# A change to a kernel

A Trainium2 kernel in Tile. Each change is traced through the code before it is run; then its result is given, and at the end why.

## The inputs

From the reference program:

~~~python
D_MODEL = 4096
BATCH = 1
SEQ = 256
DEPTH = 1
HEAD_DIM = 64
MIX_WIDTH = D_MODEL
RWKV_WIDTH = 3 * D_MODEL // 8
FOX_WIDTH = 3 * D_MODEL // 8
MEM_WIDTH = D_MODEL // 4
RWKV_HEADS = RWKV_WIDTH // HEAD_DIM
FOX_HEADS = FOX_WIDTH // HEAD_DIM
MEM_HEADS = 4
MEM_HEAD_DIM = MEM_WIDTH // MEM_HEADS
N_MEM = 256
DECAY_LORA = 128
ICLR_LORA = 128
Q_BLOCK = 128
RMS_EPS = 1e-6
GN_EPS = 64e-5
RWKV_SHIFT_SPLITS = [RWKV_WIDTH, RWKV_WIDTH, RWKV_WIDTH, DECAY_LORA, ICLR_LORA]
RWKV_SHIFT_WIDTH = 3 * RWKV_WIDTH + DECAY_LORA + ICLR_LORA
REST_SPLITS = [RWKV_WIDTH, FOX_WIDTH, FOX_WIDTH, FOX_WIDTH, FOX_HEADS, FOX_WIDTH, MEM_WIDTH, MEM_WIDTH]
REST_WIDTH = RWKV_WIDTH + 4 * FOX_WIDTH + FOX_HEADS + 2 * MEM_WIDTH
IN_WIDTH = RWKV_SHIFT_WIDTH + REST_WIDTH
kernel_name = "hymba_rwkv7_fox_memxattn_layer"
_first_inputs = setup_inputs
_narrow_inputs = setup_inputs
~~~

The reference program's inputs, by name, type and shape:

~~~text
x: float32 [1, 256, 4096]
mem: float32 [1, 256, 4096]
g_pre: float32 [1, 4096]
w_in: float32 [1, 4096, 14616]
mu_rwkv: float32 [1, 4864]
w0: float32 [1, 1536]
w_decay_up: float32 [1, 128, 1536]
a0: float32 [1, 1536]
w_iclr_up: float32 [1, 128, 1536]
k_k: float32 [1, 1536]
k_a: float32 [1, 1536]
r_k: float32 [1, 24, 64]
ln_x_w: float32 [1, 1536]
ln_x_b: float32 [1, 1536]
b_f: float32 [1, 24]
g_mem: float32 [1, 4096]
w_mem_kv: float32 [1, 4096, 2048]
w_out: float32 [1, 4096, 4096]
g_post: float32 [1, 4096]
~~~

## The kernel

This version passes the check below.

~~~python
from contextlib import ExitStack
import numpy as np
import concourse.bass as bass
import concourse.tile as tile
from concourse import mybir
F32 = mybir.dt.float32
F32R = mybir.dt.float32r
AF = mybir.ActivationFunctionType
ALU = mybir.AluOpType
AX = mybir.AxisListType
PSUM = bass.MemoryType.PSUM
P = 128
T = 256
D = 4096
KT = D // P
HD = 64
NH = 24
NPAIR = NH // 2
WID = NH * HD
CH = 64
NCH = T // CH
RMS_EPS = 1e-6
GN_EPS = 64e-5
DECAY_C = float(np.exp(-0.5))
NEG = -3.0e38
O_R, O_K, O_V, O_WL, O_AL = 0, 1536, 3072, 4608, 4736
O_GR, O_FQ, O_FK, O_FV, O_FL, O_GF, O_MQ, O_GM = (
    4864, 6400, 7936, 9472, 11008, 11032, 12568, 13592)
def _tiles_order():
    t = [("mem", 128 * i) for i in range(8)]
    for h in range(4):
        t += [("in", O_MQ + 256 * h + 128 * j) for j in range(2)]
        t += [("in", O_GM + 256 * h + 128 * j) for j in range(2)]
    t += [("in", O_WL), ("in", O_AL)]
    for g in range(6):
        for o in (O_R, O_K, O_V, O_GR):
            t += [("in", o + 256 * g + 128 * j) for j in range(2)]
        for p in (2 * g, 2 * g + 1):
            t += [("in", o + 128 * p) for o in (O_FQ, O_FK, O_GF)]
    return t
W_TILES = _tiles_order()
W_INDEX = {k: i for i, k in enumerate(W_TILES)}
Y_ORDER = list(range(24, 32)) + list(range(0, 24))
C_ID, C_MASK, C_CAUS, C_BLK, C_TRI, C_X0, C_ONE, C_SEL, C_END = 0, 128, 256, 384, 512, 640, 896, 1024, 1048
def _constants():
    c = np.zeros((P, C_END), np.float32)
    i = np.arange(P)
    c[:, C_ID:C_ID + P] = np.eye(P)
    s, t = (i % CH)[:, None], np.arange(CH)[None, :]
    c[:, C_MASK:C_MASK + CH] = s < t
    c[:, C_MASK + CH:C_MASK + 2 * CH] = s <= t
    c[:, C_CAUS:C_CAUS + P] = np.where(i[None, :] <= i[:, None], 0.0, NEG)
    c[:, C_BLK:C_BLK + P] = (i[:, None] // HD) == (i[None, :] // HD)
    c[:, C_TRI:C_TRI + P] = i[:, None] <= i[None, :]
    dup = (i % 32) // 8
    x0 = np.zeros((P, 32, 8), np.float32)
    for d in range(4):
        for k in range(8):
            x0[dup == d, d * 8 + k, k] = 1.0
    c[:, C_X0:C_X0 + 256] = x0.reshape(P, 256)
    c[:, C_ONE:C_ONE + P] = 1.0
    for k in range(NH):
        c[k, C_SEL + k] = c[NH + k, C_SEL + k] = 1.0
    return c
_PCOLS = [("g_pre", 32), ("g_mem", 32), ("mu_rwkv", 38), ("w0", 12), ("a0", 12), ("k_k", 12),
          ("k_a", 12), ("r_k", 12), ("ln_x_w", 12), ("ln_x_b", 12)]
P_OFF = {}
_o = 0
for _n, _w in _PCOLS:
    P_OFF[_n] = _o
    _o += _w
P_END = _o
def pack(inputs):
    f = {k: np.ascontiguousarray(v) for k, v in inputs.items()}
    w_in = f["w_in"].reshape(D, -1)
    w_mem = f["w_mem_kv"].reshape(D, -1)
    w_out = f["w_out"].reshape(D, D)
    x = f["x"].reshape(T, D)
    mem = f["mem"].reshape(T, D)
    wT = np.empty((len(W_TILES), P, KT, P), np.float32)
    for i, (src, off) in enumerate(W_TILES):
        w = w_in if src == "in" else w_mem
        wT[i] = w[:, off:off + P].reshape(KT, P, P).transpose(1, 0, 2)
    wN = np.empty((2, P, KT, 512), np.float32)
    for i in range(2):
        wN[i] = w_mem[:, 1024 + 512 * i:1536 + 512 * i].reshape(KT, P, 512).transpose(1, 0, 2)
    wV = np.empty((6, P, KT, 256), np.float32)
    for i in range(6):
        wV[i] = w_in[:, O_FV + 256 * i:O_FV + 256 * i + 256].reshape(KT, P, 256).transpose(1, 0, 2)
    wO = np.empty((8, P, KT, 512), np.float32)
    wo = w_out.reshape(KT, P, D)[Y_ORDER]
    for i in range(8):
        wO[i] = wo[:, :, 512 * i:512 * i + 512].transpose(1, 0, 2)
    wL = np.ascontiguousarray(w_in[:, O_FL:O_FL + NH].reshape(KT, P, NH).transpose(1, 0, 2))
    lora = np.stack([f["w_decay_up"].reshape(P, 6, 256), f["w_iclr_up"].reshape(P, 6, 256)], axis=2)
    par = np.concatenate([f[n].reshape(w, P).T for n, w in _PCOLS], axis=1)
    return {
        "x": x, "mem": mem,
        "xT": np.ascontiguousarray(x.T.reshape(KT, P, T).transpose(1, 0, 2)),
        "memT": np.ascontiguousarray(mem.T.reshape(KT, P, T).transpose(1, 0, 2)),
        "wT": wT, "wN": wN, "wV": wV, "wO": wO, "wL": wL,
        "lora": np.ascontiguousarray(lora),
        "par": np.ascontiguousarray(par),
        "b_f": f["b_f"].reshape(1, NH),
        "g_post": f["g_post"].reshape(1, D),
        "cst": _constants(),
    }
def f32(ap):
    return ap.bitcast(F32)
class Layer:
    def __init__(self, tc, a, ctx, dbg=None):
        self.tc, self.nc, self.a, self.dbg = tc, tc.nc, a, dbg or {}
        pool = lambda **k: ctx.enter_context(tc.tile_pool(**k))
        self.cp = pool(name="cp", bufs=1)
        self.wp = pool(name="wp", bufs=3)
        self.p4 = pool(name="p4", bufs=16)
        dr = pool(name="dr", bufs=1, space=bass.MemoryType.DRAM)
        self.ydram = [dr.tile([P, 4, T], F32, name=f"yd{i}") for i in range(8)]
        self.ncum = dr.tile([NH, T], F32, name="ncum")
        self.pj = pool(name="pj", bufs=4, space=PSUM)
        self.bg = pool(name="bg", bufs=4, space=PSUM)
    def slot(self, name, dt=F32):
        return self.p4.tile([P, 4, T], dt, tag="p4", name=name)
    def psb(self, name):
        return self.bg.tile([P, 512], F32, tag="bg", name=name)
    def setup(self):
        nc, cp = self.nc, self.cp
        self.cst = cp.tile([P, C_END], F32, name="cst")
        self.par = cp.tile([P, P_END], F32, name="par")
        self.eps = cp.tile([P, 2], F32, name="eps")
        nc.vector.memset(self.eps[:, 0:1], RMS_EPS)
        nc.vector.memset(self.eps[:, 1:2], GN_EPS)
        self.ident = self.cst[:, C_ID:C_ID + P]
        self.blk = self.cst[:, C_BLK:C_BLK + P]
        self.ones = self.cst[:, C_ONE:C_ONE + P]
    def prm(self, name, i, rows=slice(0, P)):
        o = P_OFF[name] + i
        return self.par[rows, o:o + 1]
    def wsplit(self, src, shape, name):
        nc = self.nc
        raw = self.wp.tile(shape, F32, tag="raw", name=f"raw{name}", bufs=4)
        nc.sync.dma_start(raw, src)
        wh = self.wp.tile(shape, F32R, tag="wh", name=f"wh{name}")
        wl = self.wp.tile(shape, F32R, tag="wl", name=f"wl{name}")
        nc.scalar.activation(wh, raw, AF.Copy)
        nc.vector.tensor_tensor(wl, raw, f32(wh), ALU.subtract)
        return wh, wl
    def proj_t(self, key, xs, name):
        nc = self.nc
        i = W_INDEX[key]
        ps = self.pj.tile([P, 512], F32, tag="pj", name=f"pj{name}")
        o = ps[:, 0:T]
        for j in range(4):
            with self.tc.high_priority(offset=self.ahead):
                wh, wl = self.wsplit(self.a["wT"][i, :, 8 * j:8 * j + 8, :], [P, 8, P], f"{name}_{j}")
            for k in range(8):
                kt = 8 * j + k
                xh, xl = (s[kt // 4][:, kt % 4, :] for s in xs)
                nc.tensor.matmul(o, wh[:, k, :], xh, start=(kt == 0), stop=False)
                nc.tensor.matmul(o, wh[:, k, :], xl, start=False, stop=False)
                nc.tensor.matmul(o, wl[:, k, :], xh, start=False, stop=(kt == KT - 1))
        return o
    def proj_n(self, src, xs, name):
        nc = self.nc
        nco = src.shape[2]
        kc = 1024 // nco
        ps = [self.pj.tile([P, 512], F32, tag="pj", name=f"pn{name}_{t}")[:, 0:nco] for t in range(2)]
        for j in range(KT // kc):
            with self.tc.high_priority(offset=self.ahead):
                wh, wl = self.wsplit(src[:, kc * j:kc * j + kc, :], [P, kc, nco], f"n{name}_{j}")
            for k in range(kc):
                kt = kc * j + k
                for t in range(2):
                    xh, xl = (s[kt // 4][:, kt % 4, P * t:P * t + P] for s in xs)
                    nc.tensor.matmul(ps[t], xh, wh[:, k, :], start=(kt == 0), stop=False)
                    nc.tensor.matmul(ps[t], xh, wl[:, k, :], start=False, stop=False)
                    nc.tensor.matmul(ps[t], xl, wh[:, k, :], start=False, stop=(kt == KT - 1))
        return ps
    def rstd_of(self, src, pool, name):
        nc = self.nc
        ss = self.cp.tile([P, 2, 4], F32, name=f"ss{name}")
        for t in range(2):
            for q in range(4):
                st = pool.tile([P, 1024], F32, tag="xraw", name=f"nat{name}{t}{q}", bufs=3)
                nc.sync.dma_start(st, src[P * t:P * t + P, 1024 * q:1024 * q + 1024])
                nc.scalar.activation(st, st, AF.Square, accum_out=ss[:, t, q:q + 1])
        r = self.cp.tile([P, 2], F32, name=f"r{name}")
        nc.vector.tensor_reduce(r, ss, AX.X, ALU.add)
        nc.scalar.activation(r, r, AF.Sqrt, bias=self.eps[:, 0:1], scale=1.0 / D)
        nc.vector.reciprocal(r, r)
        dg = pool.tile([P, T], F32, tag="dg", name=f"dg{name}", bufs=1)
        for t in range(2):
            nc.vector.tensor_scalar(dg[:, P * t:P * t + P], self.ident, r[:, t:t + 1], None, ALU.mult)
        ps = self.psb(f"rb{name}")
        nc.tensor.matmul(ps[:, 0:T], self.ones, dg, start=True, stop=True)
        rb = pool.tile([P, T], F32, tag="rb", name=f"rb{name}", bufs=2)
        nc.scalar.activation(rb, ps[:, 0:T], AF.Copy)
        return r, rb
    def put_y(self, kt, y, g, pool):
        yt = pool.tile([P, T], F32, tag="yt", name=f"yt{kt}", bufs=2)
        self.nc.vector.tensor_tensor(yt, y, g, ALU.mult)
        self.nc.sync.dma_start(self.ydram[kt // 4][:, kt % 4, :], yt)
    def mem_phase(self):
        nc, tc, a = self.nc, self.tc, self.a
        with tc.tile_pool(name="pm", bufs=2) as pm:
            mh = [self.slot(f"mh{i}", F32R) for i in range(8)]
            ml = [pm.tile([P, 4, T], F32R, tag="ml", name=f"ml{i}", bufs=8) for i in range(8)]
            def split(i, src, g, h, l, rb):
                raw = pm.tile([P, 4, T], F32, tag="xraw", name=f"{g}raw{i}", bufs=3)
                nc.sync.dma_start(raw, src[:, 4 * i:4 * i + 4, :])
                for k in range(4):
                    sc = self.prm(g, 4 * i + k)
                    if rb is None:
                        nc.scalar.activation(h[:, k, :], raw[:, k, :], AF.Copy, scale=sc)
                        nc.vector.scalar_tensor_tensor(l[:, k, :], raw[:, k, :], sc, f32(h[:, k, :]),
                                                       ALU.mult, ALU.subtract)
                    else:
                        nc.vector.scalar_tensor_tensor(raw[:, k, :], raw[:, k, :], sc, rb,
                                                       ALU.mult, ALU.mult)
                        nc.scalar.activation(h[:, k, :], raw[:, k, :], AF.Copy)
                        nc.vector.tensor_tensor(l[:, k, :], raw[:, k, :], f32(h[:, k, :]), ALU.subtract)
            nc.sync.dma_start(self.par, a["par"])
            for i in range(8):
                split(i, a["memT"], "g_mem", mh[i], ml[i], None)
            nc.sync.dma_start(self.cst, a["cst"])
            ms = (mh, ml)
            rm, rmb = self.rstd_of(a["mem"], pm, "m")
            mk = [pm.tile([P, 4, T], F32, name=f"mk{i}", bufs=1) for i in range(2)]
            mv = [pm.tile([P, 4, T], F32, name=f"mv{i}", bufs=1) for i in range(2)]
            for i in range(2):
                ps = self.proj_n(a["wN"][i], ms, f"mv{i}")
                for t in range(2):
                    o = mv[t].rearrange("p a b -> p (a b)")[:, 512 * i:512 * i + 512]
                    nc.scalar.activation(o, ps[t], AF.Copy, scale=rm[:, t:t + 1])
            rx, rxb = self.rstd_of(a["x"], pm, "x")
            xh, xl = [], []
            self.xs = (xh, xl)
            def x_piece(i):
                xh.append(self.slot(f"xh{i}", F32R))
                xl.append(self.slot(f"xl{i}", F32R))
                split(i, a["xT"], "g_pre", xh[i], xl[i], rxb)
            for i in range(8):
                ps = self.proj_t(("mem", 128 * i), ms, f"mk{i}")
                nc.vector.tensor_tensor(mk[i // 4][:, i % 4, :], ps, rmb, ALU.mult)
                if i % 2 == 1:
                    x_piece(i // 2)
            for i in range(4, 8):
                x_piece(i)
            self.cum = self.forget_gates(pm)
            for h in range(4):
                q = pm.tile([P, 2, T], F32, tag="q", name=f"mq{h}", bufs=2)
                g = pm.tile([P, 2, T], F32, tag="g", name=f"mg{h}", bufs=2)
                for j in range(2):
                    ps = self.proj_t(("in", O_MQ + 256 * h + 128 * j), self.xs, f"mq{h}{j}")
                    nc.scalar.activation(q[:, j, :], ps, AF.Copy, scale=1.0 / 16.0)
                for j in range(2):
                    ps = self.proj_t(("in", O_GM + 256 * h + 128 * j), self.xs, f"gm{h}{j}")
                    nc.scalar.activation(g[:, j, :], ps, AF.Silu)
                sp = self.psb(f"ms{h}")
                sv = sp.rearrange("p (t m) -> p t m", t=2)
                for t in range(2):
                    for j in range(2):
                        c = 2 * h + j
                        nc.tensor.matmul(sv[:, t, :], q[:, j, P * t:P * t + P], mk[c // 4][:, c % 4, :],
                                         start=(j == 0), stop=(j == 1))
                nm = pm.tile([P, 2], F32, tag="nm", name=f"nm{h}")
                nc.vector.tensor_reduce(nm, sv, AX.X, ALU.max, negate=True)
                pr = pm.tile([P, 2, T], F32, tag="pr", name=f"pr{h}", bufs=1)
                sm = pm.tile([P, 2], F32, tag="sm", name=f"sm{h}")
                for t in range(2):
                    nc.scalar.activation(pr[:, t, :], sv[:, t, :], AF.Exp, bias=nm[:, t:t + 1],
                                         accum_out=sm[:, t:t + 1])
                nc.vector.reciprocal(sm, sm)
                for t in range(2):
                    nc.vector.tensor_scalar(pr[:, t, :], pr[:, t, :], sm[:, t:t + 1], None, ALU.mult)
                tp = self.psb(f"mt{h}")
                tv = tp.rearrange("p (m t) -> p m t", m=2)
                for t in range(2):
                    for m in range(2):
                        nc.tensor.transpose(tv[:, m, P * t:P * t + P], pr[:, t, P * m:P * m + P], self.ident)
                pt = pm.tile([P, 2, T], F32, tag="pt", name=f"pt{h}", bufs=1)
                nc.scalar.activation(pt, tv, AF.Copy)
                op = self.psb(f"mo{h}")
                ov = op.rearrange("p (d t) -> p d t", d=2)
                for d in range(2):
                    for m in range(2):
                        c = 256 * h + 128 * d
                        nc.tensor.matmul(ov[:, d, :], mv[m].rearrange("p a b -> p (a b)")[:, c:c + P],
                                         pt[:, m, :], start=(m == 0), stop=(m == 1))
                for d in range(2):
                    self.put_y(2 * h + d, ov[:, d, :], g[:, d, :], pm)
    def shift_mix(self, ps, mu, out, pr, name):
        nc = self.nc
        pt = pr.tile([P, T + 1], F32, tag="pt", name=f"pt{name}", bufs=2)
        nc.gpsimd.memset(pt[:, 0:1], 0.0)
        nc.scalar.activation(pt[:, 1:T + 1], ps, AF.Copy)
        df = pr.tile([P, T], F32, tag="e", name=f"df{name}", bufs=10)
        nc.vector.tensor_tensor(df, pt[:, 0:T], pt[:, 1:T + 1], ALU.subtract)
        nc.vector.scalar_tensor_tensor(out, df, self.prm("mu_rwkv", mu), pt[:, 1:T + 1], ALU.mult, ALU.add)
    def mix_phase(self):
        nc, tc, a = self.nc, self.tc, self.a
        EV, OD = slice(0, HD), slice(HD, P)
        with tc.tile_pool(name="pr", bufs=1) as pr:
            lr = []
            for n, off, mu in (("wl", O_WL, 36), ("al", O_AL, 37)):
                t = pr.tile([P, T], F32, tag="e", name=n, bufs=10)
                self.shift_mix(self.proj_t(("in", off), self.xs, n), mu, t, pr, n)
                if n == "wl":
                    nc.scalar.activation(t, t, AF.Tanh)
                h = pr.tile([P, T], F32R, name=f"{n}h")
                l = pr.tile([P, T], F32R, name=f"{n}l")
                nc.scalar.activation(h, t, AF.Copy)
                nc.vector.tensor_tensor(l, t, f32(h), ALU.subtract)
                lr.append((h, l))
            with tc.tile_pool(name="pf", bufs=1) as pf:
                for g in range(6):
                    self.rwkv_group(g, lr, pr)
                    self.fox_group(g, pf)
    def rwkv_group(self, g, lr, pr):
        nc, tc, a = self.nc, self.tc, self.a
        EV, OD = slice(0, HD), slice(HD, P)
        half = (EV, OD)
        N = f"r{g}"
        def e(name, shape=(P, T)):
            return pr.tile(list(shape), F32, tag="e", name=f"{name}{N}", bufs=10)
        def c4(ap):
            return ap.rearrange("p (c t) -> p c t", c=NCH)
        Tt = [pr.tile([P, 2, NCH, 2, CH], F32, name=f"T{e_}{N}", tag=f"T{e_}") for e_ in range(2)]
        NG = pr.tile([P, 2, NCH, 2, CH], F32, name=f"NG{N}", tag="NG")
        PC = pr.tile([P, 2, NCH], F32, name=f"PC{N}", tag="PC", bufs=2)
        BKn = pr.tile([P, NCH, 2, 2, HD], F32, name=f"BKn{N}", tag="BKn")
        gt = pr.tile([P, 2, T], F32, name=f"gt{N}", tag="gt")
        mask = self.cst[:, C_MASK:C_MASK + P].rearrange("p (u t) -> p u t", u=2)
        Vp, bv = [], []
        with tc.high_priority(offset=self.ahead):
            lh, ll = self.wsplit(a["lora"][:, g], [P, 2, 256], f"lo{N}")
        for p in range(2):
            kp = 2 * g + p
            n = f"{N}{p}"
            kps = self.proj_t(("in", O_K + 128 * kp), self.xs, f"k{n}")
            k = e(f"k{p}")
            self.shift_mix(kps, 12 + kp, k, pr, f"k{n}")
            sq = e(f"sq{p}")
            nc.scalar.activation(sq, k, AF.Square, scale=self.prm("k_k", kp))
            ss = self.psb(f"ss{n}")[:, 0:T]
            nc.tensor.matmul(ss, self.blk, sq, start=True, stop=True)
            rn = e(f"rn{p}")
            nc.vector.tensor_scalar(rn, ss, 1e-24, None, ALU.max)
            nc.scalar.activation(rn, rn, AF.Sqrt)
            nc.vector.reciprocal(rn, rn)
            kk = e(f"kk{p}")
            nc.vector.scalar_tensor_tensor(kk, k, self.prm("k_k", kp), rn, ALU.mult, ALU.mult)
            lps = self.psb(f"lp{n}")
            for u in range(2):
                o = lps[:, T * u:T * u + T]
                h, l = lr[u]
                cs = slice(128 * p, 128 * p + 128)
                nc.tensor.matmul(o, lh[:, u, cs], h, start=True, stop=False)
                nc.tensor.matmul(o, lh[:, u, cs], l, start=False, stop=False)
                nc.tensor.matmul(o, ll[:, u, cs], h, start=False, stop=True)
            La = pr.tile([P, NCH, 96], F32, name=f"La{n}", tag="La")
            Lb = pr.tile([P, NCH, 96], F32, name=f"Lb{n}", tag="Lb")
            nc.gpsimd.memset(La[:, :, 0:32], 0.0)
            nc.gpsimd.memset(Lb[:, :, 0:32], 0.0)
            nc.scalar.activation(La[:, :, 32:96], c4(lps[:, 0:T]), AF.Sigmoid, bias=self.prm("w0", kp))
            al = e(f"al{p}")
            nc.scalar.activation(al, lps[:, T:2 * T], AF.Sigmoid, bias=self.prm("a0", kp))
            s, d = La, Lb
            for i in range(6):
                w = 1 << i
                nc.vector.tensor_tensor(d[:, :, 32:96], s[:, :, 32:96], s[:, :, 32 - w:96 - w], ALU.add)
                s, d = d, s
            Pw = pr.tile([P, NCH, CH + 1], F32, name=f"Pw{n}", tag="Pw", bufs=2)
            Pi = e(f"Pi{p}")
            nc.scalar.activation(Pw, s[:, :, 31:96], AF.Exp, scale=-DECAY_C)
            nc.scalar.activation(c4(Pi), s[:, :, 32:96], AF.Exp, scale=DECAY_C)
            nc.gpsimd.tensor_copy(PC[:, p, :], Pw[:, :, CH])
            for u, hf in enumerate(half):
                nc.vector.scalar_tensor_tensor(Tt[u][hf, p, :, 0, :], c4(kk)[hf], -1.0, Pw[hf, :, 0:CH],
                                               ALU.mult, ALU.mult)
            BK = pr.tile([P, NCH, 3, CH], F32, name=f"BK{n}", tag="BK", bufs=2)
            nc.vector.tensor_tensor(kk, kk, al, ALU.mult)
            nc.vector.tensor_tensor(BK[:, :, 1, :], c4(kk), c4(Pi), ALU.mult)
            nc.vector.tensor_scalar(al, al, -1.0, self.prm("k_a", kp), ALU.add, ALU.mult)
            km = e(f"km{p}")
            nc.vector.scalar_tensor_tensor(km, al, 1.0, k, ALU.add, ALU.mult)
            nc.vector.tensor_tensor(BK[EV, :, 2, :], c4(km)[EV], c4(Pi)[EV], ALU.mult)
            nc.vector.tensor_tensor(BK[OD, :, 0, :], c4(km)[OD], c4(Pi)[OD], ALU.mult)
            rps = self.proj_t(("in", O_R + 128 * kp), self.xs, f"r{n}")
            r = e(f"r{p}")
            self.shift_mix(rps, kp, r, pr, f"r{n}")
            for u, hf in enumerate(half):
                nc.vector.tensor_tensor(Tt[u][hf, p, :, 1, :], c4(r)[hf], Pw[hf, :, 1:CH + 1], ALU.mult)
            nc.vector.scalar_tensor_tensor(r, r, self.prm("r_k", kp), km, ALU.mult, ALU.mult)
            for u, hf in enumerate(half):
                sl = slice(1, 3) if u == 0 else slice(0, 2)
                gp = self.psb(f"gp{n}{u}").rearrange("p (c k t) -> p c k t", c=NCH, k=2)
                for c in range(NCH):
                    nc.tensor.matmul(gp[:, c], BK[hf, c, sl, :], Tt[u][hf, p, c], start=True, stop=True)
                of = half[1 - u]
                mb = lambda rows: mask[rows].unsqueeze(1).to_broadcast([HD, NCH, 2, CH])
                nc.vector.tensor_tensor(NG[hf, p], gp[hf], mb(hf), ALU.mult)
                nc.vector.tensor_tensor(Tt[u][of, p], gp[of], mb(of), ALU.mult)
            for u, hf in enumerate(half):
                sl = slice(1, 3) if u == 0 else slice(0, 2)
                bt = self.psb(f"bt{n}{u}")[:, 0:T].rearrange("p (c j) -> p c j", c=NCH)
                for c in range(NCH):
                    nc.tensor.transpose(bt[:, c], BK[hf, c, sl, :], self.ident[hf, hf])
                nc.scalar.activation(BKn[:, :, p, u, :], bt, AF.Copy)
            vps = self.proj_t(("in", O_V + 128 * kp), self.xs, f"v{n}")
            vp = pr.tile([P, T + 2 * CH], F32, name=f"vp{n}", tag="vp", bufs=3)
            nc.gpsimd.memset(vp[:, 0:CH], 0.0)
            nc.gpsimd.memset(vp[:, CH + T:], 0.0)
            v = vp[:, CH:CH + T]
            self.shift_mix(vps, 24 + kp, v, pr, f"v{n}")
            Vp.append(vp)
            bs = self.psb(f"bs{n}")[:, 0:T]
            nc.tensor.matmul(bs, self.blk, r, start=True, stop=True)
            b = pr.tile([P, T], F32, name=f"bv{n}", tag="bv", bufs=3)
            nc.vector.tensor_tensor(b, bs, v, ALU.mult)
            bv.append(b)
        for p in range(2):
            gps = self.proj_t(("in", O_GR + 128 * (2 * g + p)), self.xs, f"g{N}{p}")
            nc.scalar.activation(gt[:, p, :], gps, AF.Silu)
        ng = NG.rearrange("p a c k t -> p (a c) k t")
        for q in (32, 96):
            nc.vector.tensor_copy(ng[q:q + 32, :, 0, 0:32], ng[q:q + 32, :, 0, 32:64])
        NN = pr.tile([P, 32, 32], F32, name=f"NN{N}", tag="NN")
        src = ng[:, :, 0, 0:32].rearrange("p u t -> p t u").unsqueeze(2).to_broadcast([P, 32, 4, 8])
        nc.vector.transpose(NN, src)
        nc.vector.memset(NN.rearrange("p t s -> p (t s)")[:, ::33], 1.0)
        X = pr.tile([P, 32, 8], F32, name=f"X{N}", tag="X")
        nc.gpsimd.tensor_copy(X, self.cst[:, C_X0:C_X0 + 256].rearrange("p (i c) -> p i c", c=8))
        xt = X.rearrange("p i c -> p c i")
        for i in range(1, 32):
            tm = pr.tile([P, 8, 32], F32, name=f"tm{N}{i}", tag="tm")
            nc.vector.tensor_tensor(tm[:, :, 0:i + 1], NN[:, i, 0:i + 1].unsqueeze(1).to_broadcast([P, 8, i + 1]),
                                    xt[:, :, 0:i + 1], ALU.mult)
            nc.vector.tensor_reduce(X[:, i, :], tm[:, :, 0:i + 1], AX.X, ALU.add)
        En = pr.tile([P, 8, 32], F32, name=f"En{N}", tag="En")
        nc.vector.transpose(En.rearrange("p u (d c) -> p c d u", d=4), xt)
        Et = pr.tile([P, 8, CH], F32, name=f"Et{N}", tag="Et")
        for q in range(4):
            rows = slice(32 * q, 32 * q + 32)
            o = 32 * (q % 2)
            nc.vector.transpose(Et[rows, :, o:o + 32], En[rows])
            if q % 2:
                nc.gpsimd.memset(Et[rows, :, 0:32], 0.0)
        zp = self.psb(f"zp{N}")[:, 0:256].rearrange("p (u c) -> p u c", u=8)
        for u in range(8):
            for o in (0, 64):
                nc.tensor.matmul(zp[o + 32:o + 64, u, :], ng[o:o + 32, u, 0, 32:64], En[o:o + 32, u, :],
                                 start=True, stop=True)
        Z = pr.tile([P, 8, 32], F32, name=f"Z{N}", tag="Z")
        for o in (32, 96):
            nc.scalar.activation(Z[o:o + 32], zp[o:o + 32], AF.Copy)
        ep = self.psb(f"ep{N}")[:, 0:256].rearrange("p (u c) -> p u c", u=8)
        for u in range(8):
            for o in (0, 64):
                nc.tensor.matmul(ep[o:o + 32, u, :], Z[o + 32:o + 64, u, :], Et[o + 32:o + 64, u, 32:64],
                                 start=True, stop=True)
        for o in (0, 64):
            nc.scalar.activation(Et[o:o + 32, :, 32:64], ep[o:o + 32], AF.Copy)
        Y = pr.tile([P, 2, T], F32, name=f"Y{N}", tag="Y")
        S = pr.tile([P, 2, HD], F32, name=f"S{N}_0", tag="S", bufs=2)
        nc.gpsimd.memset(S, 0.0)
        SU = pr.tile([P, 2, 2, 2, HD], F32, name=f"SU{N}_0", tag="SU", bufs=2)
        for u, hf in enumerate(half):
            nc.gpsimd.memset(SU[hf, :, u, 0, :], 0.0)
        for c in range(NCH):
            for u, hf in enumerate(half):
                of = half[1 - u]
                tv = self.psb(f"tv{N}{c}{u}")[:, 0:P].rearrange("p (a i) -> p a i", a=2)
                for p in range(2):
                    o = CH * (c + u)
                    nc.tensor.transpose(tv[:, p], Vp[p][hf, o:o + P], self.ident[hf, hf])
                nc.scalar.activation(SU[of, :, u, :, :], tv[of].unsqueeze(2).to_broadcast([HD, 2, 2, HD]), AF.Copy)
            rp = self.psb(f"rp{N}{c}")[:, 0:P].rearrange("p (a i) -> p a i", a=2)
            for p in range(2):
                for u, hf in enumerate(half):
                    nc.tensor.matmul(rp[hf, p, :], Tt[u][:, p, c, 0, :], SU[:, p, u, 0, :], start=True, stop=True)
            R = pr.tile([P, 2, HD], F32, name=f"R{N}{c}", tag="R", bufs=2)
            nc.vector.tensor_copy(R, rp)
            up = self.psb(f"up{N}{c}")[:, 0:P].rearrange("p (a i) -> p a i", a=2)
            for p in range(2):
                for u, hf in enumerate(half):
                    nc.tensor.matmul(up[hf, p, :], Et[hf, 4 * p + c, :], R[hf, p, :], start=True, stop=True)
            nc.vector.tensor_copy(SU[EV, :, 0, 1, :], up[EV])
            nc.scalar.activation(SU[OD, :, 1, 1, :], up[OD], AF.Copy)
            if c < NCH - 1:
                sp = self.psb(f"sp{N}{c}")[:, 0:P].rearrange("p (a i) -> p a i", a=2)
                for p in range(2):
                    for u, hf in enumerate(half):
                        nc.tensor.matmul(sp[hf, p, :], BKn[:, c, p, u, :], SU[:, p, u, 1, :], start=True, stop=True)
                nc.vector.tensor_tensor(S, S, sp, ALU.add)
                Sn = pr.tile([P, 2, HD], F32, name=f"S{N}_{c + 1}", tag="S", bufs=2)
                SUn = pr.tile([P, 2, 2, 2, HD], F32, name=f"SU{N}_{c + 1}", tag="SU", bufs=2)
                nc.vector.tensor_tensor(Sn, S, PC[:, :, c:c + 1].to_broadcast([P, 2, HD]), ALU.mult)
                for u, hf in enumerate(half):
                    nc.scalar.activation(SUn[hf, :, u, 0, :], Sn[hf], AF.Copy)
            yp = self.psb(f"yp{N}{c}")[:, 0:P].rearrange("p (a t) -> p a t", a=2)
            for p in range(2):
                for u, hf in enumerate(half):
                    nc.tensor.matmul(yp[hf, p, :], SU[:, p, u, 0, :], Tt[u][:, p, c, 1, :], start=True, stop=False)
                    nc.tensor.matmul(yp[hf, p, :], SU[hf, p, u, 1, :], NG[hf, p, c, 1, :], start=False, stop=True)
            nc.scalar.activation(Y[:, :, CH * c:CH * c + CH], yp, AF.Copy)
            if c < NCH - 1:
                S, SU = Sn, SUn
        for p in range(2):
            kp = 2 * g + p
            n = f"{N}{p}"
            mp = self.psb(f"mp{n}")[:, 0:T]
            nc.tensor.matmul(mp, self.blk, Y[:, p, :], start=True, stop=True)
            yc = e(f"yc{p}")
            nc.vector.scalar_tensor_tensor(yc, mp, -1.0 / HD, Y[:, p, :], ALU.mult, ALU.add)
            sq = e(f"ysq{p}")
            nc.scalar.activation(sq, yc, AF.Square)
            vp = self.psb(f"vv{n}")[:, 0:T]
            nc.tensor.matmul(vp, self.blk, sq, start=True, stop=True)
            sd = e(f"sd{p}")
            nc.scalar.activation(sd, vp, AF.Sqrt, bias=self.eps[:, 1:2], scale=1.0 / HD)
            nc.vector.reciprocal(sd, sd)
            nc.vector.tensor_tensor(yc, yc, sd, ALU.mult)
            nc.vector.tensor_scalar(yc, yc, self.prm("ln_x_w", kp), self.prm("ln_x_b", kp), ALU.mult, ALU.add)
            nc.vector.tensor_tensor(yc, yc, bv[p], ALU.add)
            self.put_y(8 + kp, yc, gt[:, p, :], pr)
    def forget_gates(self, pf):
        nc, a = self.nc, self.a
        with self.tc.high_priority(offset=self.ahead):
            raw = self.wp.tile([P, KT, NH], F32, tag="raw", name="rawfl", bufs=4)
            nc.sync.dma_start(raw, a["wL"])
            w = pf.tile([P, KT, 2, NH], F32R, name="wfl")
            nc.scalar.activation(w[:, :, 0, :], raw, AF.Copy)
            nc.vector.tensor_tensor(w[:, :, 1, :], raw, f32(w[:, :, 0, :]), ALU.subtract)
        bf = pf.tile([P, NH], F32, name="bf")
        nc.sync.dma_start(bf, a["b_f"].to_broadcast([P, NH]))
        ps = self.pj.tile([P, 512], F32, tag="pj", name="pjfl")[0:2 * NH, 0:T]
        for k in range(KT):
            xh, xl = (s[k // 4][:, k % 4, :] for s in self.xs)
            lw = w[:, k].rearrange("p a h -> p (a h)")
            nc.tensor.matmul(ps, lw, xh, start=(k == 0), stop=False)
            nc.tensor.matmul(ps, lw, xl, start=False, stop=(k == KT - 1))
        zz = pf.tile([2 * NH, T], F32, name="zz")
        nc.scalar.activation(zz, ps, AF.Copy)
        zp = self.psb("zfl")[:, 0:2 * NH].rearrange("p (t h) -> p t h", t=2)
        for t in range(2):
            nc.tensor.matmul(zp[:, t, :], zz[:, P * t:P * t + P], self.cst[0:2 * NH, C_SEL:C_SEL + NH],
                             start=True, stop=True)
        def sm(name):
            return pf.tile([P, 2, NH], F32, name=f"fl{name}")
        z, az, u, ln, t1, lf = (sm(n) for n in ("z", "az", "u", "ln", "t1", "lf"))
        nc.vector.tensor_tensor(z, zp, bf.unsqueeze(1).to_broadcast([P, 2, NH]), ALU.add)
        nc.vector.scalar_tensor_tensor(az, z, -1.0, z, ALU.mult, ALU.max)
        nc.scalar.activation(az, az, AF.Exp, scale=-1.0)
        nc.vector.tensor_scalar(u, az, 1.0, None, ALU.add)
        nc.scalar.activation(ln, u, AF.Ln)
        nc.vector.tensor_scalar(t1, u, -1.0, None, ALU.add)
        nc.vector.tensor_tensor(t1, az, t1, ALU.subtract)
        nc.vector.reciprocal(u, u)
        nc.vector.tensor_tensor(t1, t1, u, ALU.mult)
        nc.vector.tensor_tensor(ln, ln, t1, ALU.add)
        nc.vector.scalar_tensor_tensor(lf, z, 0.0, ln, ALU.min, ALU.subtract)
        tri = self.cst[:, C_TRI:C_TRI + P]
        cp = self.psb("cum")[:, 0:2 * NH].rearrange("p (t h) -> p t h", t=2)
        nc.tensor.matmul(cp[:, 0, :], tri, lf[:, 0, :], start=True, stop=True)
        nc.tensor.matmul(cp[:, 1, :], self.ones, lf[:, 0, :], start=True, stop=False)
        nc.tensor.matmul(cp[:, 1, :], tri, lf[:, 1, :], start=False, stop=True)
        cum = self.cp.tile([P, 2, NH], F32, name="cum")
        nc.vector.tensor_copy(cum, cp)
        tp = self.psb("cumt")[0:NH, 0:T]
        for t in range(2):
            nc.tensor.transpose(tp[:, P * t:P * t + P], cum[:, t, :], self.ident)
        nt = pf.tile([NH, T], F32, name="ncum")
        nc.scalar.activation(nt, tp, AF.Copy, scale=-1.0)
        nc.sync.dma_start(self.ncum, nt)
        return cum
    def fox_group(self, g, pf):
        nc, a, cum = self.nc, self.a, self.cum
        caus = self.cst[:, C_CAUS:C_CAUS + P]
        vn = pf.tile([P, 2, 256], F32, tag="vn", name=f"vn{g}", bufs=2)
        ps = self.proj_n(a["wV"][g], self.xs, f"fv{g}")
        for t in range(2):
            nc.scalar.activation(vn[:, t, :], ps[t], AF.Copy)
        for kp in (2 * g, 2 * g + 1):
            n = f"f{kp}"
            nq = pf.tile([P, 2, T], F32, tag="nq", name=f"nq{n}", bufs=2)
            nc.sync.dma_start(nq, self.ncum[2 * kp:2 * kp + 2, :].unsqueeze(0).to_broadcast([P, 2, T]))
            qk = []
            for off, sc in ((O_FQ, 0.125), (O_FK, 1.0)):
                ps = self.proj_t(("in", off + P * kp), self.xs, f"q{off}{n}")
                t = pf.tile([P, T], F32, tag=f"q{off}", name=f"q{off}{n}", bufs=2)
                nc.scalar.activation(t, ps, AF.Copy, scale=sc)
                qk.append(t)
            q, k = qk
            gt = pf.tile([P, T], F32, tag="gt", name=f"g{n}", bufs=2)
            nc.scalar.activation(gt, self.proj_t(("in", O_GF + P * kp), self.xs, f"g{n}"), AF.Silu)
            L = pf.tile([P, 2, 3, P], F32, tag="L", name=f"L{n}", bufs=2)
            Lf = L.rearrange("p u b s -> p u (b s)")
            for u in range(2):
                hf = slice(HD * u, HD * u + HD)
                h = 2 * kp + u
                sp = self.psb(f"s{n}{u}")[:, 0:384]
                nc.tensor.matmul(sp[:, 0:P], q[hf, 0:P], k[hf, 0:P], start=True, stop=True)
                nc.tensor.matmul(sp[:, P:384], q[hf, P:T], k[hf, :], start=True, stop=True)
                nc.vector.scalar_tensor_tensor(Lf[:, u, 0:P], sp[:, 0:P], cum[:, 0, h:h + 1], nq[:, u, 0:P],
                                               ALU.add, ALU.add)
                nc.vector.scalar_tensor_tensor(Lf[:, u, P:384], sp[:, P:384], cum[:, 1, h:h + 1], nq[:, u, :],
                                               ALU.add, ALU.add)
            dg = L[:, :, ::2, :]
            nc.vector.tensor_tensor(dg, dg, caus.unsqueeze(1).unsqueeze(1).to_broadcast([P, 2, 2, P]), ALU.add)
            mx = pf.tile([P, 2, 2], F32, tag="mx", name=f"mx{n}", bufs=2)
            sm = pf.tile([P, 2, 2], F32, tag="sm", name=f"sm{n}", bufs=2)
            spans = (slice(0, P), slice(P, 384))
            for t, sl in enumerate(spans):
                nc.vector.tensor_reduce(mx[:, t, :], Lf[:, :, sl], AX.X, ALU.max, negate=True)
            for u in range(2):
                for t, sl in enumerate(spans):
                    nc.scalar.activation(Lf[:, u, sl], Lf[:, u, sl], AF.Exp, bias=mx[:, t, u:u + 1],
                                         accum_out=sm[:, t, u:u + 1])
            nc.vector.reciprocal(sm, sm)
            op = self.psb(f"o{n}")[:, 0:T]
            for u in range(2):
                hf = slice(HD * u, HD * u + HD)
                for t, sl in enumerate(spans):
                    nc.vector.tensor_scalar(Lf[:, u, sl], Lf[:, u, sl], sm[:, t, u:u + 1], None, ALU.mult)
                tp = self.psb(f"t{n}{u}")[:, 0:384]
                for b in range(3):
                    nc.tensor.transpose(tp[:, P * b:P * b + P], L[:, u, b, :], self.ident)
                pt = pf.tile([P, 384], F32, tag="pt", name=f"pt{n}{u}", bufs=2)
                nc.scalar.activation(pt, tp, AF.Copy)
                c = 128 * (kp % 2) + HD * u
                nc.tensor.matmul(op[hf, :], vn[:, 0, c:c + HD], pt[:, 0:T], start=True, stop=False)
                nc.tensor.matmul(op[hf, P:T], vn[:, 1, c:c + HD], pt[:, T:384], start=False, stop=True)
            self.put_y(20 + kp, op, gt, pf)
    def split_y(self):
        nc = self.nc
        self.yh, self.yl = [], []
        for i in range(8):
            y = self.wp.tile([P, 4, T], F32, tag="raw", name=f"y{i}", bufs=4)
            nc.sync.dma_start(y, self.ydram[i])
            h, l = self.slot(f"yh{i}", F32R), self.slot(f"yl{i}", F32R)
            for k in range(4):
                nc.scalar.activation(h[:, k, :], y[:, k, :], AF.Copy)
                nc.vector.tensor_tensor(l[:, k, :], y[:, k, :], f32(h[:, k, :]), ALU.subtract)
            self.yh.append(h)
            self.yl.append(l)
    def out_phase(self):
        nc, tc, a = self.nc, self.tc, self.a
        with tc.tile_pool(name="po", bufs=2) as po:
            yg, ss = [], po.tile([P, 2, 8], F32, name="oss", bufs=1)
            xr = [po.tile([P, 2, 512], F32, tag="xr", name=f"xr{i}", bufs=8) for i in range(8)]
            for i in range(8):
                gp = po.tile([P, 512], F32, tag="gp", name=f"gp{i}")
                nc.sync.dma_start(gp, a["g_post"][:, 512 * i:512 * i + 512].to_broadcast([P, 512]))
                ps = self.proj_n(a["wO"][i], (self.yh, self.yl), f"o{i}")
                nc.sync.dma_start(xr[i], a["x"].rearrange("(t p) d -> p t d", p=P)[:, :, 512 * i:512 * i + 512])
                yt = po.tile([P, 2, 512], F32, tag="yg", name=f"yg{i}", bufs=8)
                yg.append(yt)
                for t in range(2):
                    sq = po.tile([P, 512], F32, tag="sq", name=f"sq{i}{t}", bufs=1)
                    nc.scalar.activation(sq, ps[t], AF.Square, accum_out=ss[:, t, i:i + 1])
                    nc.vector.tensor_tensor(yt[:, t, :], ps[t], gp, ALU.mult)
            r = po.tile([P, 2], F32, name="orr", bufs=1)
            nc.vector.tensor_reduce(r, ss, AX.X, ALU.add)
            nc.scalar.activation(r, r, AF.Sqrt, bias=self.eps[:, 0:1], scale=1.0 / D)
            nc.vector.reciprocal(r, r)
            out = a["out"].rearrange("(t p) d -> p t d", p=P)
            for i in range(8):
                for t in range(2):
                    nc.vector.scalar_tensor_tensor(xr[i][:, t, :], yg[i][:, t, :], r[:, t:t + 1],
                                                   xr[i][:, t, :], ALU.mult, ALU.add)
                nc.sync.dma_start(out[:, :, 512 * i:512 * i + 512], xr[i])
def hybrid_layer(tc, a, parts="mrfo", dbg=None):
    with ExitStack() as ctx:
        l = Layer(tc, a, ctx, dbg)
        l.ahead = 2000
        l.setup()
        l.mem_phase()
        l.mix_phase()
        l.split_y()
        if "d" in parts:
            for i, (h, lo) in enumerate(zip(l.yh, l.yl)):
                tc.nc.sync.dma_start(a["dy"][0, i], f32(h).rearrange("p a b -> p (a b)"))
                tc.nc.sync.dma_start(a["dy"][1, i], f32(lo).rearrange("p a b -> p (a b)"))
        if "o" in parts:
            l.out_phase()
_INS = ["x", "mem", "xT", "memT", "wT", "wN", "wV", "wO", "wL", "lora", "par", "b_f", "g_post", "cst"]
def kernel(**inputs):
    import concourse.bacc as bacc
    from concourse.bass_utils import run_bass_kernel_spmd
    nc = bacc.Bacc("TRN2", target_bir_lowering=False, num_devices=1)
    packed = pack({k: np.asarray(v) for k, v in inputs.items()})
    arrays, a = {}, {}
    for n in _INS:
        arrays[f"in_{n}"] = packed[n]
        a[n] = nc.dram_tensor(f"in_{n}", packed[n].shape, F32, kind="ExternalInput").ap()
    a["out"] = nc.dram_tensor("out_0", (T, D), F32, kind="ExternalOutput").ap()
    with tile.TileContext(nc, schedule_with_timeline_sim=True) as tc:
        hybrid_layer(tc, a)
    r = run_bass_kernel_spmd(nc, [arrays], core_ids=[0])
    return r.results[0]["out_0"].reshape(1, T, D)
~~~

## The check

Each version is built for the chip and then run in the instruction-level simulator with its race detector on. The run must end, and the outputs must be finite and agree with the reference within bounds. A version can fail by a data race, a semaphore race, a deadlock, NaN or inf, wrong values, a read of memory that it has not written, or a refusal by the build. The simulator fills memory that was never written with NaN and refuses most reads of bytes that still belong to an earlier tile. Tile gives a tile its slot at its first write; tiles of one tag take their slots in the order in which the code first writes them, while other ready work may be reordered; a deadlock over slots is found when the kernel is built.

## Change 1, to the kernel above

~~~diff
--- before.py
+++ after.py
@@ -160,12 +160,14 @@
                 nc.tensor.matmul(o, wh[:, k, :], xl, start=False, stop=False)
                 nc.tensor.matmul(o, wl[:, k, :], xh, start=False, stop=(kt == KT - 1))
         return o
-    def proj_n(self, src, xs, name):
+    def proj_n(self, src, xs, name, pre=None):
         nc = self.nc
         nco = src.shape[2]
         kc = 1024 // nco
         ps = [self.pj.tile([P, 512], F32, tag="pj", name=f"pn{name}_{t}")[:, 0:nco] for t in range(2)]
         for j in range(KT // kc):
+            if pre:
+                pre(kc * j)
             with self.tc.high_priority(offset=self.ahead):
                 wh, wl = self.wsplit(src[:, kc * j:kc * j + kc, :], [P, kc, nco], f"n{name}_{j}")
             for k in range(kc):
@@ -219,16 +221,19 @@
                                                        ALU.mult, ALU.mult)
                         nc.scalar.activation(h[:, k, :], raw[:, k, :], AF.Copy)
                         nc.vector.tensor_tensor(l[:, k, :], raw[:, k, :], f32(h[:, k, :]), ALU.subtract)
+            ms = (mh, ml)
             nc.sync.dma_start(self.par, a["par"])
-            for i in range(8):
-                split(i, a["memT"], "g_mem", mh[i], ml[i], None)
-            nc.sync.dma_start(self.cst, a["cst"])
-            ms = (mh, ml)
-            rm, rmb = self.rstd_of(a["mem"], pm, "m")
             mk = [pm.tile([P, 4, T], F32, name=f"mk{i}", bufs=1) for i in range(2)]
             mv = [pm.tile([P, 4, T], F32, name=f"mv{i}", bufs=1) for i in range(2)]
+            ahead, self.ahead = self.ahead, 0
             for i in range(2):
-                ps = self.proj_n(a["wN"][i], ms, f"mv{i}")
+                pre = (lambda kt: kt % 4 == 0 and split(kt // 4, a["memT"], "g_mem", mh[kt // 4], ml[kt // 4], None)
+                       ) if i == 0 else None
+                ps = self.proj_n(a["wN"][i], ms, f"mv{i}", pre)
+                if i == 0:
+                    nc.sync.dma_start(self.cst, a["cst"])
+                    rm, rmb = self.rstd_of(a["mem"], pm, "m")
+                    self.ahead = ahead
                 for t in range(2):
                     o = mv[t].rearrange("p a b -> p (a b)")[:, 512 * i:512 * i + 512]
                     nc.scalar.activation(o, ps[t], AF.Copy, scale=rm[:, t:t + 1])
@@ -316,6 +321,7 @@
                 for g in range(6):
                     self.rwkv_group(g, lr, pr)
                     self.fox_group(g, pf)
+                self.split_y(pf)
     def rwkv_group(self, g, lr, pr):
         nc, tc, a = self.nc, self.tc, self.a
         EV, OD = slice(0, HD), slice(HD, P)
@@ -631,17 +637,25 @@
                 c = 128 * (kp % 2) + HD * u
                 nc.tensor.matmul(op[hf, :], vn[:, 0, c:c + HD], pt[:, 0:T], start=True, stop=False)
                 nc.tensor.matmul(op[hf, P:T], vn[:, 1, c:c + HD], pt[:, T:384], start=False, stop=True)
-            self.put_y(20 + kp, op, gt, pf)
-    def split_y(self):
+            if kp < NPAIR - 1:
+                self.put_y(20 + kp, op, gt, pf)
+            else:
+                self.last = (op, gt)
+    def split_y(self, pool):
         nc = self.nc
         self.yh, self.yl = [], []
         for i in range(8):
-            y = self.wp.tile([P, 4, T], F32, tag="raw", name=f"y{i}", bufs=4)
-            nc.sync.dma_start(y, self.ydram[i])
+            n = 3 if i == 7 else 4
+            y = self.slot(f"y{i}")
+            nc.sync.dma_start(y[:, 0:n, :], self.ydram[i][:, 0:n, :])
             h, l = self.slot(f"yh{i}", F32R), self.slot(f"yl{i}", F32R)
             for k in range(4):
-                nc.scalar.activation(h[:, k, :], y[:, k, :], AF.Copy)
-                nc.vector.tensor_tensor(l[:, k, :], y[:, k, :], f32(h[:, k, :]), ALU.subtract)
+                yk = y[:, k, :]
+                if k >= n:
+                    yk = pool.tile([P, T], F32, tag="yt", name="ytlast", bufs=2)
+                    nc.vector.tensor_tensor(yk, *self.last, ALU.mult)
+                nc.scalar.activation(h[:, k, :], yk, AF.Copy)
+                nc.vector.tensor_tensor(l[:, k, :], yk, f32(h[:, k, :]), ALU.subtract)
             self.yh.append(h)
             self.yl.append(l)
     def out_phase(self):
@@ -677,7 +691,6 @@
         l.setup()
         l.mem_phase()
         l.mix_phase()
-        l.split_y()
         if "d" in parts:
             for i, (h, lo) in enumerate(zip(l.yh, l.yl)):
                 tc.nc.sync.dma_start(a["dy"][0, i], f32(h).rearrange("p a b -> p (a b)"))
~~~

### Trace

1. The hunks, in order.
   - `proj_n` gains `pre`, called with `kc * j` before each weight split. It touches no buffer itself.
   - In `mem_phase`, `ms` moves up. The eight `split` calls (pool tag `xraw`, tiles `mh`/`ml`) move into `pre` of the first `wN` projection. The `cst` load and `rstd_of(mem)` move after that projection. `self.ahead` is 0 for its weights.
   - `mix_phase` calls `self.split_y(pf)` inside the `pf` and `pr` scopes.
   - `fox_group` skips `put_y` for kp = 11 and keeps `(op, gt)` in `self.last`.
   - `split_y` takes `y` from `self.slot` (tag `p4`, 16 slots) instead of `wp` tag `raw` (4 slots). For i = 7 it loads only 3 of 4 rows and computes the fourth into tag `yt`.
   - `hybrid_layer` drops the later `l.split_y()`.

2. Does `pre` fill every row before it is read? `src.shape[2]` is 512, so `kc` = 2 and j runs 0..15. `pre` receives 0, 2, 4, ..., 30. At 0 it splits piece 0 (rows kt 0..3), at 2 nothing, at 4 piece 1, and at 28 piece 7. The matmuls of j = 0 read kt 0 and 1, both in piece 0. Those of j = 15 read kt 30 and 31, in piece 7, written at j = 14. The lambda's `kt % 4 == 0 and split(kt // 4, ...)` precedes each read. The `par` load is traced before all of it, so `prm(g, ...)` is written. Covered.

3. Is `cst` written before its first read? `rstd_of` reads `self.ident` and `self.ones`, and it is called directly after `nc.sync.dma_start(self.cst, a["cst"])`. The projection reads neither. `rm` is made at i = 0 and used in the evacuation of i = 0 and of i = 1; `rmb` is used later in the `mk` loop. No missing name.

4. Can the moved `rstd_of` block on slots? At i = 0 two `pj` banks are held by `ps` until scaled by `rm`. `rstd_of` takes its bank from `bg` (4 banks), and its `pm` tiles are `xraw` (3 slots), `dg` (1) and `rb` (2). The `xraw` tiles of `split` are released by their own readers, which do not depend on `rm`. No cycle. `self.ahead` is restored after the first projection, so `x_piece` and later weights behave as before. With `self.ahead` at 0, weights only come later; their order within `raw`, `wh` and `wl` still follows the code.

5. `p4` in `mem_phase`: `mh` takes 8. `x_piece(0..3)` takes 8 more, filling 16. The last `ms` reader is `proj_t` of `mk7`, traced before `x_piece(3)`. Pieces 4..7 then take the 8 slots that `mh` releases. The total at the end is 16 for `xh`/`xl`. This fits exactly.

6. `self.last`: `op` is the `bg` tile of kp = 11 and `gt` a `pf` tile of the same iteration. Both are read in `split_y(pf)` while `pf` is open. One PSUM input and one SBUF input on VectorE is legal, because the Trainium skill's PSUM page limits a VectorE instruction to one tensor input from PSUM. The skipped row is 20 + 11 = 31, which is `ydram[7][:, 3, :]`, exactly the row outside `y[:, 0:3, :]`. So no unwritten DRAM row is read. `y[:, 3, :]` of i = 7 is never written, and with k = 3 ≥ n = 3 it is never read. The `yt` tag has 2 slots, whose earlier tiles are released by their DMA to `ydram`. Sound.

7. How many `p4` slots does `split_y` need at once? The first-write order is y0, yh0, yl0, y1, yh1, yl1, ..., y7, yh7, yl7: 24 tiles on 16 slots. All `xh`/`xl` tiles are eventually released, their last readers being group 5's projections, all traced before `split_y`.
   - i = 0: y0, yh0 and yl0 hold 3. After k = 3, y0 is released, leaving 2.
   - i = 3 (middle): 6 held from before, plus y3, yh3 and yl3 = 9, falling to 8.
   - i = 6: 12 + 3 = 15, falling to 14.
   - i = 7: 14 held, y7 makes 15, yh7 makes 16, and yl7 needs a 17th.

8. Can y7 be released before yl7 is first written? The first write of yl7 is `nc.vector.tensor_tensor(l[:, k, :], yk, f32(h[:, k, :]), ALU.subtract)` at k = 0, with `yk = y[:, 0, :]`. That instruction itself reads y7 and yh7, so both must be live when yl7 gets its slot. y7 is released only after the k = 2 subtraction, which also writes yl7. y7 therefore cannot free the slot.

9. Can an earlier yh or yl be released? Their readers are in `out_phase`, run because the default `parts="mrfo"` contains "o". Each of its eight `proj_n` calls reads all of `self.yh` and `self.yl` for kt 0..31. yh0 is read by group o7 as well as o0. Each group ends on kt 28..31, which are yh7 and yl7. With 2 `pj` banks per group and 4 in all, o2 cannot start until a bank of o0 or o1 is evacuated. Group o0 needs yl7. So no reader set of yh0..yh6 or yl0..yl6 completes before yl7 exists. The cycle: yl7 waits for a slot, every slot's release waits on yl7.

10. Does the old form show the same count? There `y` came from `wp` tag `raw`, so `p4` carried only 8 + 8 = 16 tiles. The change adds the one tile that exceeds the pool. `self.p4 = pool(name="p4", bufs=16)` is untouched by the diff.

11. Remaining place: `split_y` inside the `pr`/`pf` scopes opens no new pool. SBUF growth is nil, since `y` uses existing `p4` slots.

12. Weighing: the memory-phase reordering and the last-row shortcut close. The slot demand of 17 on 16 at i = 7 holds on every schedule, since the subtraction has y7 as input and yl7 as output while 15 other tiles are pinned. It should surface at the build as a deadlock over slots of tag `p4`, before any value is computed.

Verdict before the run: it deadlocks (chance of passing: 3 in 100).

### Result

The version deadlocked.

~~~text
DeadlockException: Deadlock detected!
Tile gp2_20786 (needed by I-20787, InstDMACopy from kernel.py::668) is waiting for a slot of tag 'gp' of pool 'po' (bufs=2); all of that tag's slots are held by gp0_20186, gp1_20486.
Tile yl7_20161 (needed by I-20171, InstTensorTensor from kernel.py::658) is waiting for a slot of tag 'p4' of pool 'p4' (bufs=16); all of that tag's slots are held by y7_20158, yh0_20076, yh1_20088, yh2_20100, yh3_20112, yh4_20124, yh5_20136, yh6_20148, yh7_20160, yl0_20077, yl1_20089, yl2_20101, yl3_20113, yl4_20125, yl5_20137, yl6_20149.
Tile whno1_15_20762 (needed by I-20764, InstActivation from kernel.py::145) is waiting for a slot of tag 'wh' of pool 'wp' (bufs=3); all of that tag's slots are held by whno0_14_20444, whno0_15_20462, whno1_14_20744.
Tile rawno2_3_20844 (needed by I-20845, InstDMACopy from kernel.py::142) is waiting for a slot of tag 'raw' of pool 'wp' (bufs=4); all of that tag's slots are held by rawno1_15_20760, rawno2_0_20790, rawno2_1_20808, rawno2_2_20826.
If the tiles on a line above must be live at the same time, raise bufs= for their tag or give some of them another tag.
  line 711, in kernel: with tile.TileContext(nc, schedule_with_timeline_sim=True) as tc:
~~~

## Trying a fix

Steps 7 to 9 found it: the `yl7` line at kernel.py::658 is their seventeenth `p4` tile, with `y7` and `yh0`..`yl6` pinned; the `gp`, `wh` and `raw` lines follow. Piece 7 needs staging outside `p4`; its rows fit the existing `yt` slots, leaving `raw` to weights.

~~~diff
--- before.py
+++ after.py
@@ -646,13 +646,17 @@
         self.yh, self.yl = [], []
         for i in range(8):
-            n = 3 if i == 7 else 4
-            y = self.slot(f"y{i}")
-            nc.sync.dma_start(y[:, 0:n, :], self.ydram[i][:, 0:n, :])
+            if i < 7:
+                y = self.slot(f"y{i}")
+                nc.sync.dma_start(y, self.ydram[i])
             h, l = self.slot(f"yh{i}", F32R), self.slot(f"yl{i}", F32R)
             for k in range(4):
-                yk = y[:, k, :]
-                if k >= n:
-                    yk = pool.tile([P, T], F32, tag="yt", name="ytlast", bufs=2)
-                    nc.vector.tensor_tensor(yk, *self.last, ALU.mult)
+                if i < 7:
+                    yk = y[:, k, :]
+                else:
+                    yk = pool.tile([P, T], F32, tag="yt", name=f"ytlast{k}", bufs=2)
+                    if k < 3:
+                        nc.sync.dma_start(yk, self.ydram[i][:, k, :])
+                    else:
+                        nc.vector.tensor_tensor(yk, *self.last, ALU.mult)
                 nc.scalar.activation(h[:, k, :], yk, AF.Copy)
                 nc.vector.tensor_tensor(l[:, k, :], yk, f32(h[:, k, :]), ALU.subtract)
~~~

At i = 7 `p4` holds the 14 tiles of pieces 0 to 6 plus `yh7` and `yl7`, exactly 16; `y6` is released by its own split. Each `yt` row is freed after its copy and subtraction, so two slots suffice and no space is added. Rows 28 to 30 are stored before being read. A fault hidden behind the deadlock, such as a scope-end space dependency, remains possible but looks unlikely. Chance of passing: 90 in 100.

The patched version passed the check.

The pass confirms that `p4` fits once piece 7 is staged elsewhere; the patched version was not run on a chip. The patch cures the fault. It gives up the single three-row load of piece 7: three one-row loads and the product share two `yt` slots, so row 2 waits until the split of an earlier row has freed a slot, and row 3 until another has. The `raw` tag, where `y` was before the change, is another place for piece 7.

## Why change 1 failed

The rule that decides the case is that an instruction's inputs and its output must all hold slots at the output's first write. That a slot is taken at the first write comes from the check's description; that it is freed only after the last access is not stated there, but the message's list of holders fits it.

Before the change the staging tile lived in tag `raw` of `wp`, so `split_y` took only the eight `yh` and eight `yl` from `p4`, exactly its `bufs=16`.

On a chip. The build stops while the instructions are being ordered, so no program exists and nothing reaches a chip.

The trace in hindsight. The trace's verdict was right, and by the true cause. Steps 7 to 9 decided it and hold: the count, the subtraction that ties input to output, and the output projections that cannot end early.

The patched version keeps the reordered memory phase, the skipped last `put_y` and the product computed from `self.last`, so its pass agrees with steps 2 to 6 on them, though no run tested any of these hunks alone. It does not keep the three-row load, which it splits by row.

To carry over. When a staging tile is moved into the tag of the long-lived tiles it feeds, count the last trip at the output's first write: all pinned tiles, plus the staging input, plus the new outputs, against `bufs`.
